# A change to a kernel

A Trainium2 kernel in raw Bass. Each change is traced through the code before it is run; then its result is given, and at the end why.

## The inputs

From the reference program:

~~~python
D_MODEL = 1024
BATCH = 1
SEQ = 128
DEPTH = 1
DEC_BATCH = 1
DEC_SEQ = 512
PAST_LEN = 128
GRID_W = 64
ROPE_BASE = 10000.0
EPS = 1e-6
NEG_INF = -1e30
Q_BLOCK = 128
A_HEADS = 4
A_HEAD_DIM = 64
A_V_DIM = 2 * A_HEAD_DIM
A_WIDTH = A_HEADS * A_V_DIM
B_HEADS = 8
B_KV_HEADS = 2
B_GROUP = B_HEADS // B_KV_HEADS
B_HEAD_DIM = 64
B_WIDTH = B_HEADS * B_HEAD_DIM
WINDOW = 128
QA_COLS = A_HEADS * 2 * A_HEAD_DIM
KA_COLS = A_HEADS * 2 * A_HEAD_DIM
VA_COLS = A_WIDTH
QB_COLS = B_WIDTH
KB_COLS = B_KV_HEADS * B_HEAD_DIM
VB_COLS = B_KV_HEADS * B_HEAD_DIM
GATE_COLS = 2 * D_MODEL
IN_COLS = QA_COLS + KA_COLS + VA_COLS + QB_COLS + KB_COLS + VB_COLS + GATE_COLS
N_GROUPS = 4
EXPERTS_PER_GROUP = 8
N_EXPERTS = N_GROUPS * EXPERTS_PER_GROUP
TOP_K = 2
D_EXPERT = 512
MOE_BLOCK = 128
kernel_name = "hybrid_diffattn_swa_hmoe_dit_step"
_drawn_inputs = setup_inputs
def setup_inputs(seed: int = 0) -> dict:
    key = jax.random.key(seed)
    ks = iter(jax.random.split(key, 40))
    f = jnp.float32
    def nrm(shape, scale=1.0):
        return jax.random.normal(next(ks), shape, f) * scale
    def gain(shape):
        return 1.0 + nrm(shape, 0.05)
    D = D_MODEL
    return {
        'x_prompt': nrm((BATCH, SEQ, D)),
        'x_sample': nrm((DEC_BATCH, DEC_SEQ, D)),
        'c': nrm((DEC_BATCH, D)),
        'cache_diff_k': nrm((DEC_BATCH, DEPTH, PAST_LEN, A_HEADS, 2, A_HEAD_DIM)),
        'cache_diff_v': nrm((DEC_BATCH, DEPTH, PAST_LEN, A_HEADS, A_V_DIM)),
        'cache_swa_k': nrm((DEC_BATCH, DEPTH, PAST_LEN, B_KV_HEADS, B_HEAD_DIM)),
        'cache_swa_v': nrm((DEC_BATCH, DEPTH, PAST_LEN, B_KV_HEADS, B_HEAD_DIM)),
        'c_ctx': nrm((D,)),
        'w_ada': nrm((DEPTH, D, 6 * D), 0.5 * D ** -0.5),
        'b_ada': nrm((DEPTH, 6 * D), 0.01),
        'g_pre_mix': gain((DEPTH, D)),
        'g_post_mix': gain((DEPTH, D)),
        'g_pre_ffn': gain((DEPTH, D)),
        'g_post_ffn': gain((DEPTH, D)),
        'w_in': nrm((DEPTH, D, IN_COLS), D ** -0.5),
        'lam_q1': nrm((DEPTH, A_HEAD_DIM), 0.1),
        'lam_k1': nrm((DEPTH, A_HEAD_DIM), 0.1),
        'lam_q2': nrm((DEPTH, A_HEAD_DIM), 0.1),
        'lam_k2': nrm((DEPTH, A_HEAD_DIM), 0.1),
        'g_diff_head': gain((DEPTH, A_V_DIM)),
        'sink': nrm((DEPTH, B_HEADS), 0.5),
        'w_proj_a': nrm((DEPTH, A_WIDTH, D), A_WIDTH ** -0.5),
        'w_proj_b': nrm((DEPTH, B_WIDTH, D), B_WIDTH ** -0.5),
        'w_out': nrm((DEPTH, D, D), D ** -0.5),
        'w_router_group': nrm((DEPTH, D, N_GROUPS), D ** -0.5),
        'b_router_group': nrm((DEPTH, N_GROUPS), 0.01),
        'w_router_expert': nrm((DEPTH, D, N_EXPERTS), D ** -0.5),
        'b_router_expert': nrm((DEPTH, N_EXPERTS), 0.01),
        'w_e1': nrm((DEPTH, N_EXPERTS, D, D_EXPERT), D ** -0.5),
        'w_e3': nrm((DEPTH, N_EXPERTS, D, D_EXPERT), D ** -0.5),
        'w_e2': nrm((DEPTH, N_EXPERTS, D_EXPERT, D), D_EXPERT ** -0.5),
    }
def setup_inputs(seed=0):
    import zlib
    import numpy as np
    out = dict(_drawn_inputs(seed))
    spreads = {}
    factors = {'g_post_ffn': 3.918, 'lam_k2': 2.694, 'sink': 8.0, 'b_router_expert': 3.017}
    for name, (base, spread) in spreads.items():
        noise = np.random.default_rng([zlib.crc32(name.encode()), seed]).standard_normal(out[name].shape)
        drawn = base * np.exp(spread * noise) if base else spread * noise
        out[name] = __import__('jax').numpy.asarray(drawn.astype(out[name].dtype))
    for name, factor in factors.items():
        out[name] = (out[name] * factor).astype(out[name].dtype)
    return out
~~~

## The kernel

This version passes the check below. Parts that the changes do not touch are left out, as marked.

~~~python
from contextlib import ExitStack
import numpy as np
import concourse.bass as bass
from concourse import mybir
ALU = mybir.AluOpType
ACT = mybir.ActivationFunctionType
F32 = mybir.dt.float32
F32R = mybir.dt.float32r
BF16 = mybir.dt.bfloat16
I32 = mybir.dt.int32
U32 = mybir.dt.uint32
AX = mybir.AxisListType
# ... lines 13 to 17 left out
NT = TOK // P
# ... lines 19 to 28 left out
EPS = 1e-6
# ... lines 30 to 69 left out
    passes, met = [], {1: 0, 2: 0, 4: 0}
# ... lines 71 to 93 left out
        after, slot, n = min(freed)
# ... lines 95 to 98 left out
def build(nc, t):
# ... lines 100 to 115 left out
    with ExitStack() as ctx:
        def sem(name):
            return ctx.enter_context(nc.semaphore(name))
# ... lines 119 to 161 left out
        stat = at("stat", 64)
# ... lines 163 to 284 left out
        eps = at("eps", 1)
# ... lines 286 to 365 left out
        cs_done = ranks_made = sem("silu_c_done_or_experts_ranked")
        ada_mm = sem("ada_piece_done")
        ada_ev = sem("ada_rows_copied")
        ada_col = sem("ada_columns_made")
        mod_part = sem("modulation_part_done")
        fold_done = ids_mm = sem("fold_made_or_expert_numbers_summed")
        mod_done = sem("modulation_columns_done")
        sq_done = sem("x_squares_done")
        rstd_done = sem("x_rstd_done")
        xn_done = sem("x_normed")
        xt_done = sem("x_tile_transposed")
        hf_done = round_done = sem("h_slice_done_or_round_positions_ready")
        hh_done = ov_h1 = sem("h_hi_done_or_later_first_product_done")
        hl_done = ov_h3 = sem("h_lo_done_or_later_second_product_done")
        kc_tr = sem("cache_keys_transposed")
        kc_cp = s_taken = sem("output_columns_taken_or_cache_keys_copied")
        late_in = sem("late_inputs_landed")
        acc_free = sem("accumulator_evacuated")
        rope_b = gi_done = sem("rope_sin_part_done_or_gather_column_copied")
        rope_done = sem("rope_done")
        zt_done = sem("projection_transposed")
        zt_cp = sem("transposed_projection_copied")
        cache_in = kv_out = sem("caches_landed_or_new_kv_stored")
        gate_out = [sem(f"gates_tile{i}_stored") for i in range(NT)]
        ve_link = sem("vector_chain")
        po_link = sem("gpsimd_chain")
        ac_link = sem("scalar_chain")
        qk_hi = sem("query_key_hi_done")
        qk_lo = sem("query_key_lo_done")
        s_half = sem("first_map_scores_done")
        s_done = sem("scores_done")
        mx_done = sem("score_max_done")
        ex_done = sem("exp_done")
        pa_done = sem("probabilities_ready")
        pt_done = sem("probabilities_transposed")
        pt_dve = sem("transposes_copied_by_vector")
        pt_act = sem("transposes_copied_by_scalar")
        pv_done = sem("values_summed")
        o_cp = sem("attention_output_copied")
        o_ready = si_done = sem("attention_rows_ready_or_scatter_column_copied")
        oh_done = sem("attention_hi_done")
        ol_done = sem("attention_lo_done")
        b_tr = sem("modulation_transposed")
        b_cp = sem("modulation_transposed_copied")
        rt_mm = sem("shift_and_router_products_done")
        rt_cp = sem("router_products_copied")
        yrs = sem("merged_rstd_done")
        ysum = sem("merged_mean_squares")
        xsum = sem("x1_mean_squares")
        x1rs = sem("x1_rstd_done")
        h2_part = sem("h2_scaled")
        h2t_v = sem("last_h2_half_copied_by_vector")
        g_in = [sem(f"gate_slot{i}_landed") for i in range(GATE_SLOTS)]
        mod_out = sem("modulation_rows_stored")
        b_in = sem("modulation_rows_landed")
        g2_in = sem("last_gate_rows_landed")
        mix_done = sem("mix_part_or_gated_half_done")
        mt_done = sem("mix_transposed")
        mh_done = sem("mix_hi_done")
        ml_done = sem("mix_lo_done")
        x2_in = [sem(f"x_tile{i}_landed_again") for i in range(NT)]
        y_cp = sem("merged_rows_copied")
        x1_done = sem("x1_done")
        x1sq = sem("x1_squares_done")
        h2_done = sem("h2_rows_done")
        h2_out = sem("h2_stored")
        h2t_done = sem("h2_transposed")
        h2t_cp = sem("h2_transposed_copied")
        rl_done = sem("router_logits_done")
        r_exp_in = sem("router_exponents_ready")
        m_ready = sem("assignments_ready")
        pre_done = sem("positions_counted")
        oc_done = sem("slot_onehot_done")
        tab_mm = sem("slot_table_summed")
        tab_done = sem("slot_tables_ready")
        cnt_done = sem("largest_count_ready")
        moe_g = [sem(f"expert_rows{i}_gathered") for i in range(2)]
        moe_xt = sem("expert_rows_transposed")
        moe_xc = sem("expert_x_columns_copied")
        moe_mm = sem("expert_unit_done")
        moe_si = sem("expert_silu_done")
        moe_gp = sem("expert_product_done")
        moe_gt = sem("expert_product_transposed")
        moe_gc = sem("expert_g_columns_copied")
        moe_ya = sem("expert_y_copied_by_scalar")
        moe_yv = sem("expert_y_copied_by_vector")
        moe_sc = [sem(f"expert_y_scattered{i}") for i in range(2)]
        c_sum = sem("pair_summed")
        c_sq = sem("pair_squares_done")
        c_rs = sem("pair_rstd_done")
        c_out = sem("final_rows_ready")
        final_out = sem("y_zeros_or_final_rows_stored")
        all_scattered = sem("all_expert_rows_stored")
        row_dmas = sem("row_dmas_issued")
        lam_part = c_recip = sem("lambda_dots_or_pair_roots_done")
        lam_sum = last_weights = sem("lambda_inputs_or_last_weights_ready")
        lam_exp = r_exp = sem("lambda_or_router_exponentials_done")
        head_sum = sem("head_squares_summed")
        c_part = sem("pair_parts_done")
        c_gate = sem("pair_gated")
# ... lines 466 to 532 left out
        before = [sum(1 for n in range(NU) if n % RAW_MIX == s) for s in range(RAW_MIX)] + [1] * 8
# ... lines 534 to 692 left out
        def _(po):
            chain = [0]
            def link(ins):
                chain[0] += 1
                ins.then_inc(po_link, 1)
                po.wait_ge(po_link, chain[0])
# ... lines 699 to 706 left out
            link(po.memset(eps[:, :], EPS))
# ... lines 708 to 723 left out
            def rsqrt(out, in_, n, scale):
                link(po.tensor_scalar(out, in_, scale, EPS, ALU.mult, ALU.add))
# ... lines 726 to 728 left out
            rsqrt(stat[:, 8:8 + NT], stat[:, 0:NT], NT, 1.0 / D).then_inc(rstd_done, 1)
# ... lines 730 to 772 left out
                                                           z[:, n, :, 32 - 32 * hf_:64 - 32 * hf_], s, ALU.mult)
                        else:
                            nh = 2 if c == 4 else 8
                            z = zs[:, i, 0:nh * HD].rearrange("p (h d) -> p h d", h=nh)
                            o = rt[:, b, 0:nh * HD].rearrange("p (h d) -> p h d", h=nh)
                            for hf_ in range(2):
                                s = S[:, 32 * hf_:32 * hf_ + 32].unsqueeze(1).broadcast_to([P, nh, 32])
                                ins = po.tensor_tensor(o[:, :, 32 * hf_:32 * hf_ + 32],
                                                       z[:, :, 32 - 32 * hf_:64 - 32 * hf_], s, ALU.mult)
                        ins.then_inc(rope_b, 1)
                        rope_no += 1
                if c >= 5:
                    for i in range(NT):
                        po.wait_ge(acc_free, 5 * c + i + 1)
                        po.dma_start(gates_d[i * P:(i + 1) * P, (c - 5) * 512:(c - 4) * 512], zs[:, i, :]).then_inc(gate_out[i], 16)
            po.wait_ge(b_cp, 1)
            po.dma_start(mod_d.rearrange("r (k p) -> (r k) p", p=P), arow[0:64, 0:P]).then_inc(mod_out, 16)
            po.wait_ge(lam_part, 2)
            po.memset(lam[:, :], 0.0).then_inc(const_made, 1)
            for q in range(NOUT):
                if steps[last_step[q]][0] != "diff":
                    continue
                po.wait_ge(ex_done, EXC[last_step[q]])
                sums = map_sums[:, AH * q:AH * (q + 1)]
                link(po.tensor_tensor(stat[:, 28:32], sums, sums, ALU.mult))
                link(po.tensor_scalar(stat[:, 28:32], stat[:, 28:32], EPS, 0.0, ALU.mult, ALU.add))
                po.wait_ge(head_sum, AH * (1 + sum(1 for x in range(q) if steps[last_step[x]][0] == "diff")))
                link(po.tensor_scalar(stat[:, 24:28], stat[:, 16:20], 1.0 / AV, 0.0, ALU.mult, ALU.add))
                link(po.tensor_tensor(stat[:, 24:28], stat[:, 24:28], stat[:, 28:32], ALU.add))
                link(po.tensor_tensor(stat[:, 24:28], stat[:, 24:28], half[:, 0:AH], ALU.pow))
                o3 = orow[:, :].rearrange("p (h e) -> p h e", h=AH)
                po.tensor_tensor(o3, o3, stat[:, 24:28].unsqueeze(2).broadcast_to([P, AH, AV]), ALU.mult).then_inc(o_ready, 1)
            for m in range(4 * NT):
                g, i = m // NT, m % NT
                branch, n, slot = g % 2, g // 2, m % GATE_SLOTS
                if m == 0:
                    po.wait_ge(s_done, NDIFF)
                if g == 0:
                    po.wait_ge(gate_out[i], 64)
                if m == GATE_SLOTS:
                    po.wait_ge(pv_done, NSTEP)
                    po.wait_ge(mod_out, 16)
                    for r in range(6):
                        po.dma_start(br_v[:, r, :], mod_d[r].partition_broadcast(P)).then_inc(b_in, 16)
                if m >= GATE_SLOTS:
                    po.wait_ge(mix_done, m - GATE_SLOTS + 1)
                po.dma_start(gst[:, slot, :], gates_d[i * P:(i + 1) * P, branch * D + n * 512:branch * D + n * 512 + 512]).then_inc(g_in[slot], 16)
            for i in range(NT):
# ... lines 821 to 836 stand in the diff
            last_row, last_pair = po.to_reg(TOK - 1), po.to_reg(2 * TOK - 1)
            po.wait_ge(h2_out, 16 * NT)
            def gather(p):
                if p >= 1:
                    po.wait_ge(moe_xt, p)
                if p == 1:
                    po.wait_ge(pass_done, 3)
                po.sem_inc(row_dmas, 1)
                par = p % 2
                po.indirect_dma_start(out=xg[:, :], out_offset=None, in_=h2_d,
                                      in_offset=bass.IndirectOffsetOnAxis(pass_rows(tab_g, pass_g, p), 0),
                                      bounds_check=last_row, oob_is_err=False).then_inc(moe_g[par], 16)
            def scatter(p):
                par = p % 2
                po.wait_ge(moe_ya, p + 1)
                po.wait_ge(moe_yv, p + 1)
                po.sem_inc(row_dmas, 1)
                po.indirect_dma_start(out=y_d, out_offset=bass.IndirectOffsetOnAxis(pass_rows(tab_s, pass_s, p), 0),
                                      in_=ysb[:, :], in_offset=None,
                                      bounds_check=last_pair, oob_is_err=False).then_inc(moe_sc[par], 16)
            def last_slot_weights():
                po.wait_ge(g2_in, 48)
                po.sem_inc(row_dmas, 1)
                po.indirect_dma_start(out=last_slot_w[:, :], out_offset=None, in_=wk_d,
                                      in_offset=bass.IndirectOffsetOnAxis(pass_rows(tab_s, pass_s, NP - 1), 0),
                                      bounds_check=last_pair, oob_is_err=False).then_inc(g2_in, 16)
            po.wait_ge(tab_done, 1)
            po.wait_ge(final_out, 16)
            gather(0)
            po.wait_ge(tile_mm, 5 * NS)
            po.wait_ge(rt_mm, 1 + NT)
            for x in range(2):
                po.dma_start(g2[x], mod_d[6 + x].partition_broadcast(P)).then_inc(g2_in, 16)
            po.wait_ge(last_weights, 2)
            po.dma_start(wk_d.rearrange("(t p k) o -> p t (k o)", p=P, k=2), wk[:, :].rearrange("p (t k) -> p t k", k=2)).then_inc(g2_in, 16)
            gather(1)
            for p in range(NP - 1):
                if p + 2 < NP:
                    gather(p + 2)
                if p == 0:
                    last_slot_weights()
                scatter(p)
            for x in range(2):
                po.wait_ge(moe_sc[x], 16 * (N_PAR[x] - (x == LAST_PAR)))
            po.sem_inc(all_scattered, 1)
            def later_round(r):
                po.wait_ge(tab_done, r + 1)
# ... lines 884 to 914 left out
        def _(ac):
            chain = [0]
            def link(ins):
                chain[0] += 1
                ins.then_inc(ac_link, 1)
                ac.wait_ge(ac_link, chain[0])
# ... lines 921 to 952 left out
            for x, i in enumerate((0, 2, 4)):
# ... lines 954 to 956 left out
                ac.activation(squares_a[:, :], xrow[:, i, :], ACT.Square, accum_out=stat[:, i:i + 1]).then_inc(sq_done, 1)
            split_hi(0)
            ac.wait_ge(rstd_done, 1)
            for i in (0, 2, 4):
                ac.activation(xrow[:, i, :], xrow[:, i, :], ACT.Copy, scale=stat[:, 8 + i:9 + i]).then_inc(xn_done, 1)
# ... lines 962 to 989 left out
            for c in range(9):
                if c == 5:
                    ac.wait_ge(lam_sum, 1)
                    ac.activation(lamv[:, 2:4], lamv[:, 0:2], ACT.Exp).then_inc(lam_exp, 1)
# ... lines 994 to 1022 left out
            ac.activation(lamv[:, 6:7], lamv[:, 0:1], ACT.Exp)
            ac.wait_ge(b_tr, 1)
            ac.activation(arow[0:64, 0:P], bank(7)[0:64, 0:P], ACT.Copy).then_inc(b_cp, 1)
            def exponentials(i):
# ... lines 1027 to 1040 left out
                for m in range(2):
# ... lines 1042 to 1044 left out
                    ac.activation(e[:, m * w:(m + 1) * w], s_view(i)[:, m, :], ACT.Exp, bias=soft[:, 16 * b + m:16 * b + m + 1],
                                  accum_out=total).then_inc(ex_done, 1)
                if kind == "swa":
                    ac.activation(soft[:, 16 * b + 4:16 * b + 6], soft[:, 16 * b + 10:16 * b + 12], ACT.Exp).then_inc(ex_done, 1)
            exponentials(0)
            exponentials(1)
            for i in range(NSTEP):
                for q in range(NOUT):
                    if last_step[q] == i - 1 and steps[i - 1][0] == "diff":
                        ac.wait_ge(pv_done, i)
                        if q:
                            ac.wait_ge(pt_done, use_no[("o", q - 1, 0)] + 1)
                        ac.activation(orow[:, :], bank(7), ACT.Copy).then_inc(o_cp, 1)
                def copied(js):
                    for j in js:
                        g = groups(i)[j]
                        ac.wait_ge(pt_done, use_no[("p", i, j)] + 1)
                        if i >= 2:
                            ac.wait_ge(pv_done, i - 1)
                        a, w = (i % 2) * 1024 + 512 * j, len(g) * P
                        ac.activation(pt[:, a:a + w], bank(column_bank(i, j))[:, 0:w], ACT.Copy).then_inc(pt_act, 1)
                copied([j for j in range(len(groups(i))) if copier(i, j) == "act"])
                for q in flush.get(i, []):
                    if q < TAKEN:
                        attention_take(ac, q)
                if i + 2 < NSTEP:
                    exponentials(i + 2)
                for q in flush.get(i, []):
                    attention_hi(ac, q)
                if 1 <= i < 6:
                    if i == 1:
                        ac.wait_ge(tile_mm, 5 * 18)
                    qk_high(7 + i)
                if i in half_steps:
                    x = half_steps.index(i)
                    split_hi_half(18 + x // 2, x % 2)
            for q in flush.get(NSTEP, []):
                attention_hi(ac, q)
            for x in range(20, 24):
                split_hi(x)
            for m in range(2 * NT):
                ac.wait_ge(mt_done, m + 1)
                i, j = m // 2, m % 2
                ac.activation(ah[:, 4 * j:4 * j + 4, i * P:(i + 1) * P], bank(5 + m % 3).rearrange("p (k n) -> p k n", k=4), ACT.Copy).then_inc(mh_done, 1)
            split_hi(24)
            def merged_rows(n, i):
                ac.wait_ge(tile_mm, 5 * (23 + 2 * n) + i + 1)
                if n + i:
# ... lines 1093 to 1098 stand in the diff
                    ac.wait_ge(x1sq, i)
                ac.activation(pt[:, 1024:2048], xrow[:, i, :], ACT.Square, scale=1.0 / 32, accum_out=stat[:, 32 + i:33 + i]).then_inc(x1sq, 1)
            def h2_columns(i):
                for j in range(2 if i < NT - 1 else 1):
                    ac.wait_ge(h2t_done, 2 * i + j + 1)
                    if i >= 2:
                        ac.wait_ge(rt_mm, 1 + i - 1)
                    ac.activation(h2T_v[i % 2][:, j * 512:j * 512 + 512], bank(h2_bank(i, j)), ACT.Copy).then_inc(h2t_cp, 1)
# ... lines 1107 to 1112 stand in the diff
                merged_rows(1, i)
                if 0 < i < NT - 1:
                    x1_squares(i - 1)
            def logit_rows(i):
                ac.wait_ge(rt_mm, 1 + i + 1)
# ... lines 1118 to 1135 stand in the diff
                par = p % 2
                ac.wait_ge(moe_xt, p + 1)
                ac.activation(expert_xT[:, par * D:(par + 1) * D], bank(0, 2), ACT.Copy).then_inc(moe_xc, 1)
            def silu(p):
                ac.wait_ge(moe_mm, unit_end(p, 1, 1))
                if p:
                    ac.wait_ge(moe_gp, p)
                ac.activation(gsil[:, :], bank(2), ACT.Silu).then_inc(moe_si, 1)
            def y_half(p):
                par = p % 2
                ac.wait_ge(moe_mm, unit_end(p, 2, 1))
                if p:
                    ac.wait_ge(moe_sc[1 - par], 16 * ((p + 1) // 2))
                ac.activation(ysb[:, 0:512], bank(5), ACT.Copy).then_inc(moe_ya, 1)
            def first_part(i, again):
                ac.wait_ge(x_in[i], 32 + 16 * again)
                if not again and i == 0:
                    ac.wait_ge(last_weights, 2)
                y0 = raw_pair(i)[:, 0:D]
                ac.activation(y0, y0, ACT.Copy, scale=wk[:, 2 * i:2 * i + 1]).then_inc(c_part, 1)
            x_columns_copied(0)
            for p in range(NP):
                silu(p)
                if p + 1 < NP:
                    x_columns_copied(p + 1)
                y_half(p)
            def later_round(r):
                with ac.Fori(0, NE) as e:
                    n = ac.snap(e + (NE * (r - 1) + 1))
                    ac.wait_ge(moe_xt, n + NP)
                    ac.activation(expert_xT[:, 0:D], bank(0, 2), ACT.Copy).then_inc(moe_xc, 1)
                    ac.wait_ge(ov_h1, n + KD)
                    ac.activation(gsil[:, :], bank(2), ACT.Silu).then_inc(moe_si, 1)
                    ac.wait_ge(moe_gt, n + NP)
                    ac.activation(gT[:, :], bank(4), ACT.Copy).then_inc(moe_gc, 1)
                    ac.wait_ge(moe_mm, n + N_UNITS)
                    ac.activation(ysb[:, 0:512], bank(5), ACT.Copy).then_inc(moe_ya, 1)
            def pair_root(i, again):
                n = NT * again + i
                if again:
                    ac.wait_ge(c_sum, n + 1)
                    rows_ = raw_pair(i)[:, 0:D]
                else:
                    ac.wait_ge(c_mm, 1 + i + 1)
                    rows_ = bank(SUM_BANK[i], 2)
                if n:
                    ac.wait_ge(c_sq, n)
                ac.activation(pt[:, 1024:2048], rows_, ACT.Square, scale=1.0 / 32, accum_out=stat[:, i:i + 1]).then_inc(c_sq, 1)
                ac.wait_ge(c_sq, n + 1)
                ac.activation(stat[:, 8 + i:9 + i], stat[:, i:i + 1], ACT.Sqrt, bias=eps[:, 0:1]).then_inc(c_rs, 1)
# ... lines 1186 to 1202 left out
        def _(pe):
# ... lines 1204 to 1443 left out
                            lambda k: ah[:, k, sl], lambda k: al[:, k, sl], True, True).then_inc(tile_mm, 1)
                    if g == 3 and i:
                        transpose_mix(i - 1)
            transpose_mix(NT - 1)
            for n in range(2):
                for u in range(2):
                    s = 22 + 2 * n + u
                    pe.wait_ge(lo_done, s + 1)
                    for i in range(NT):
                        if n == 0 and u == 0:
                            pe.wait_ge(mh_done, 2 * i + 2)
                            pe.wait_ge(ml_done, 2 * i + 2)
                        if n == 1 and u == 0:
                            pe.wait_ge(y_cp, i + 1)
                        sl = slice(i * P, (i + 1) * P)
                        product(bank(i), [(4 * u + kk, kk) for kk in range(4)], whi(s % HL), wlo(s % HL),
                                lambda k: ah[:, k, sl], lambda k: al[:, k, sl], u == 0, u == 1).then_inc(tile_mm, 1)
                    if n == 0 and u == 0:
                        shift = modc[:, :].rearrange("p (j s) -> p j s", s=2)
                        for k in range(KD):
                            ins = pe.matmul(bank(7)[0:NR, 0:2], wr_v[:, k, :], shift[:, 24 + k, :], start=(k == 0), stop=(k == KD - 1))
                        ins.then_inc(rt_mm, 1)
            def transpose_h2(i):
                pe.wait_ge(h2_part, i + 1)
                for j in range(2):
                    if i >= 2:
                        pe.wait_ge(h2t_cp, 2 * (i - 2) + j + 1)
                    elif i == 1:
                        pe.wait_ge(y_cp, 5 + j + 1)
                    for x in range(4):
                        k = 4 * j + x
                        ins = pe.transpose(bank(h2_bank(i, j))[:, x * P:(x + 1) * P], yr[:, i, k * P:(k + 1) * P], ident[:, :])
                    ins.then_inc(h2t_done, 1)
            def router(i):
                pe.wait_ge(h2t_cp, min(2 * i + 2, 2 * NT - 1))
                if i == NT - 1:
                    pe.wait_ge(h2t_v, 1)
                pe.wait_ge(rt_cp, i - 1) if i >= 2 else pe.wait_ge(y_cp, 8 + i)
                for k in range(KD):
                    ins = pe.matmul(bank(2 + i % 2)[0:NR, 0:P], wr_v[:, k, :], h2T_v[i % 2][:, k * P:(k + 1) * P], start=(k == 0), stop=(k == KD - 1))
                ins.then_inc(rt_mm, 1)
            def logits(i):
                pe.wait_ge(rt_cp, i + 1)
                pe.transpose(bank(7)[:, i * NR:(i + 1) * NR], rlT[:, i % 2 * P:(i % 2 + 1) * P], ident[0:NR, 0:NR]).then_inc(rl_done, 1)
            transpose_h2(0)
            transpose_h2(1)
            router(0)
# ... lines 1491 to 1502 stand in the diff
            pe.wait_ge(m_ready, 1)
            m3 = m16[:, :].rearrange("p (t e) -> p t e", t=NT)
            for i in range(NT):
                for a in range(i):
                    pe.matmul(bank(5)[:, i * NE:(i + 1) * NE], ones16[:, :], m3[:, a, :], start=(a == 0), stop=False)
                pe.matmul(bank(5)[:, i * NE:(i + 1) * NE], upper16[:, :], m3[:, i, :], start=(i == 0), stop=True)
            for a in range(NT):
                ins = pe.matmul(bank(5)[:, NT * NE:(NT + 1) * NE], ones16[:, :], m3[:, a, :], start=(a == 0), stop=(a == NT - 1))
            ins.then_inc(pre_done, 1)
            def slot_table(r):
                for x in range(2 * NT):
                    if x % NT == 0:
                        pe.wait_ge(oc_done, 2 * r + x // NT + 1)
                    ins = pe.matmul(bank(7)[:, 0:2 * NE], roc[:, x * P:(x + 1) * P], slot_val[:, x * 2 * NE:(x + 1) * 2 * NE], start=(x == 0), stop=(x == 2 * NT - 1))
                ins.then_inc(tab_mm, 1)
            slot_table(0)
            for h in range(2):
                for x in range(2 * NT):
                    a = x * 2 * NE + h * NE
                    ins = pe.matmul(bank(4)[0:NE, h * P:(h + 1) * P], slot_val[:, a:a + NE], roc[:, x * P:(x + 1) * P], start=(x == 0), stop=(x == 2 * NT - 1))
            ins.then_inc(tabt_mm, 1)
            pe.wait_ge(ranks_made, 2)
            pe.matmul(bank(6)[0:1, 2 * NE:2 * NE + RANKED], tokval[0:NE, 0:1], perm[0:NE, :], start=True, stop=True)
            pe.matmul(bank(6)[:, 0:2 * NE], ones_row[0:NE, :], excess[0:NE, :], start=True, stop=True).then_inc(ids_mm, 1)
            def pass_tables():
                pe.wait_ge(tabt_cp, 2)
                for n, first, step in ((1, 0, ALONE), (2, ALONE, PAIRS), (4, ALONE + 2 * PAIRS, QUADS)):
                    if not step:
                        continue
                    w, col = P // n, 64 + {1: 0, 2: ALONE, 4: ALONE + PAIRS}[n]
                    for x in range(n):
                        for h in range(2):
                            ins = pe.matmul(bank(7)[x * w:(x + 1) * w, col:col + step], tabT[0:NE, h * P:h * P + w], perm[0:NE, first + x * step:first + (x + 1) * step],
                                            start=(h == 0), stop=(h == 1))
                ins.then_inc(pass_mm, 1)
            xg_v = xg[:, :].rearrange("p (q k) -> p k q", k=KD)
            gp_v = gprod[:, :].rearrange("p (q k) -> p k q", k=4)
            def rows_transposed():
                for k in range(KD):
                    ins = pe.transpose(bank(k // 4)[:, (k % 4) * P:(k % 4 + 1) * P], xg_v[:, k, :], ident[:, :])
                return ins
            def g_transposed():
                for k in range(4):
                    ins = pe.transpose(bank(4)[:, k * P:(k + 1) * P], gp_v[:, k, :], ident[:, :])
                return ins
            def up_half(out, u, par, slots):
                n = max(2, len(slots))
# ... lines 1550 to 1658 left out
        def _(ve):
            chain = [0]
            def link(ins):
                chain[0] += 1
                ins.then_inc(ve_link, 1)
                ve.wait_ge(ve_link, chain[0])
# ... lines 1665 to 1715 left out
            for x, i in enumerate((1, 3)):
# ... lines 1717 to 1719 left out
                ve.tensor_tensor_reduce(squares_v[:, :], xrow[:, i, :], xrow[:, i, :], 1.0, 0.0, ALU.mult, ALU.add, stat[:, i:i + 1]).then_inc(sq_v, 1)
            ve.wait_ge(rstd_done, 1)
            for i in (1, 3):
                ve.tensor_scalar(xrow[:, i, :], xrow[:, i, :], stat[:, 8 + i:9 + i], None, ALU.mult).then_inc(xn_v, 1)
# ... lines 1724 to 1832 left out
            def combine(i):
# ... lines 1834 to 1836 left out
                if kind == "diff":
                    link(ve.reciprocal(so[:, 6:7], so[:, 3:4]))
# ... lines 1839 to 1842 left out
                else:
# ... lines 1844 to 1846 left out
                    ve.reciprocal(r8, so[:, 2:4]).then_inc(pa_done, 1)
# ... lines 1848 to 1856 left out
            def head_squares(q):
                ve.wait_ge(o_cp, q + 1)
                for h in range(AH):
                    a = orow[:, h * AV:(h + 1) * AV]
                    ve.tensor_tensor_reduce(osq[:, h * AV:(h + 1) * AV], a, a, 1.0, 0.0, ALU.mult, ALU.add, stat[:, 16 + h:17 + h]).then_inc(head_sum, 1)
# ... lines 1862 to 1884 left out
                    if last_step[q] == i - 1 and steps[i - 1][0] == "diff":
                        head_squares(q)
                if i + 3 < NSTEP:
                    maximum(i + 3)
                for q in flush.get(i - 1, []):
                    attention_lo(ve, q)
                if 1 <= i < 6:
                    qk_low(7 + i)
                if i - 1 in half_steps:
                    x = half_steps.index(i - 1)
                    split_lo_half(18 + x // 2, x % 2)
            output(NOUT - 1)
            for q in flush.get(NSTEP, []):
                attention_lo(ve, q)
            def mix_low(i):
                for m in range(2 * i, 2 * i + 2):
                    j = m % 2
                    ve.wait_ge(mh_done, m + 1)
                    d = (slice(None), slice(4 * j, 4 * j + 4), slice(i * P, (i + 1) * P))
                    ve.tensor_tensor(al[d], bank(5 + m % 3).rearrange("p (k n) -> p k n", k=4), ah[d].bitcast(F32), ALU.subtract).then_inc(ml_done, 1)
            split_lo(20)
            for g in range(4):
                for i in range(NT):
                    m, n = 5 * g + i, g // 2
                    ve.wait_ge(tile_mm, 5 * (18 + g) + i + 1)
                    ve.wait_ge(g_in[m % GATE_SLOTS], 16 * (m // GATE_SLOTS + 1))
                    if m == 0:
                        ve.wait_ge(oh_done, NOUT)
                        ve.wait_ge(ol_done, NOUT)
                    dst = xrow[:, i, n * 512:n * 512 + 512]
                    if g % 2 == 0:
                        ve.tensor_tensor(dst, bank(i), gst[:, m % GATE_SLOTS, :], ALU.mult).then_inc(mix_done, 1)
                    else:
                        ve.wait_ge(mix_done, m)
                        link(ve.tensor_tensor(mtmp, bank(i), gst[:, m % GATE_SLOTS, :], ALU.mult))
                        ve.tensor_tensor(dst, dst, mtmp, ALU.add).then_inc(mix_done, 1)
                    if g == 3 and i:
                        mix_low(i - 1)
                if g < 3:
                    split_lo(21 + g)
            mix_low(NT - 1)
            split_lo(24)
            split_lo(25)
            ve.wait_ge(b_in, 16 * 6)
            def gated(n, i):
                ve.wait_ge(y_cp, 5 * n + i + 1)
                half_row = yr[:, i, n * 512:n * 512 + 512]
# ... lines 1932 to 1938 stand in the diff
            def mean_square(i):
                ve.wait_ge(x1sq, i + 1)
# ... lines 1941 to 1951 stand in the diff
                ve.tensor_tensor(yr[:, i, :], yr[:, i, :], br_v[:, 4 + min(i, 1), :], ALU.add).then_inc(h2_done, 1)
            merged_mean_square(0)
            for i in range(NT):
                gated(1, i)
# ... lines 1956 to 1968 stand in the diff
            ve.tensor_copy(h2T_v[(NT - 1) % 2][:, 512:1024], bank(h2_bank(NT - 1, 1))).then_inc(h2t_v, 1)
            for i in range(2, NT):
                shifted_h(i)
            ve.wait_ge(rl_done, NT)
            L = rL[:, :].rearrange("p (t n) -> p t n", t=NT)
            link(ve.tensor_tensor(L, bank(7)[:, 0:NT * NR].rearrange("p (t n) -> p t n", t=NT), br[:, :].unsqueeze(1).broadcast_to([P, NT, NR]), ALU.add))
            def s5(x):
                return rsm[:, x * NT:(x + 1) * NT]
            def wide(a, n):
                return a.unsqueeze(2).broadcast_to([P, NT, n])
            E3 = rex[:, :].rearrange("p (t n) -> p t n", t=NT)
            T1 = rt1.rearrange("p (t n) -> p t n", t=NT)
            T2 = rt2.rearrange("p (t n) -> p t n", t=NT)
            LE = rle[:, :].rearrange("p (t n) -> p t n", t=NT)
            OH = [o.rearrange("p (t n) -> p t n", t=NT) for o in oh]
            io = iota32[:, :].unsqueeze(1).broadcast_to([P, NT, NE])
            def first_of(onehot, vals, best, n, at_):
                link(ve.tensor_tensor(T1[:, :, 0:n], vals, wide(best, n), ALU.not_equal))
                link(ve.scalar_tensor_tensor(T1[:, :, 0:n], T1[:, :, 0:n], 64.0, io[:, :, 0:n], ALU.mult, ALU.add))
                link(ve.tensor_reduce(at_, T1[:, :, 0:n], AX.X, ALU.min))
                link(ve.tensor_tensor(onehot, io[:, :, 0:n], wide(at_, n), ALU.is_equal))
            link(ve.reduce_max(s5(0), L[:, :, 0:NG], AX.X))
            link(ve.tensor_tensor(E3[:, :, 0:NG], L[:, :, 0:NG], wide(s5(0), NG), ALU.subtract))
            first_of(T2[:, :, 0:NG], L[:, :, 0:NG], s5(0), NG, s5(1))
            link(ve.tensor_scalar(T2[:, :, 0:NG], T2[:, :, 0:NG], 1.0, -NEG, ALU.subtract, ALU.mult))
            link(ve.tensor_tensor(LE.rearrange("p t (g e) -> p t g e", g=NG), L[:, :, NG:NR].rearrange("p t (g e) -> p t g e", g=NG),
                                  T2[:, :, 0:NG].unsqueeze(3).broadcast_to([P, NT, NG, EPG]), ALU.add))
            link(ve.reduce_max(s5(2), LE, AX.X))
            first_of(OH[0], LE, s5(2), NE, s5(3))
            link(ve.scalar_tensor_tensor(LE, OH[0], 2 * NEG, LE, ALU.mult, ALU.add))
            link(ve.reduce_max(s5(4), LE, AX.X))
            first_of(OH[1], LE, s5(4), NE, s5(5))
            ve.tensor_tensor(m16[:, :], oh[0], oh[1], ALU.add).then_inc(m_ready, 1)
            every = ohw[:, :].rearrange("p (k t n) -> p k t n", k=2, t=NT)
            value = slot_val[:, :].rearrange("p (k t h n) -> p k t h n", k=2, t=NT, h=2)
            link(ve.tensor_tensor(value[:, :, :, 0, :], every, tokval[:, 0:2].unsqueeze(2).unsqueeze(3).broadcast_to([P, 2, NT, NE]), ALU.mult))
            link(ve.tensor_tensor(value[:, :, :, 1, :], every, tokval[:, 2:2 + NT].unsqueeze(1).unsqueeze(3).broadcast_to([P, 2, NT, NE]), ALU.mult))
            ve.wait_ge(pre_done, 1)
            taken = rtw[:, :].rearrange("p (k n) -> p k n", k=2)
            link(ve.tensor_tensor(taken, ohw[:, :].rearrange("p (k n) -> p k n", k=2), bank(5)[:, 0:NT * NE].unsqueeze(1).broadcast_to([P, 2, NT * NE]), ALU.mult))
            link(ve.tensor_reduce(slot_pos[:, :], rtw[:, :].rearrange("p (x n) -> p x n", n=NE), AX.X, ALU.add))
            def slot_table(r, pos):
                for k in range(2):
                    ve.tensor_tensor(roc[:, k * NT * P:(k + 1) * NT * P].rearrange("p (t n) -> p t n", t=NT), cidx[:, :].unsqueeze(1).broadcast_to([P, NT, P]),
                                     pos[:, k * NT:(k + 1) * NT].unsqueeze(2).broadcast_to([P, NT, P]), ALU.is_equal).then_inc(oc_done, 1)
                ve.wait_ge(tab_mm, r + 1)
                link(ve.tensor_scalar(table_low[:, :], bank(7)[:, 0:NE], -1.0, None, ALU.add))
# ... lines 2016 to 2045 left out
            link(ve.reciprocal(wk_v[:, :, 0], s5(6)))
# ... lines 2047 to 2117 left out
            def final_rows(i, again):
                n = NT * again + i
                ve.wait_ge(c_rs, n + 1)
                ve.reciprocal(stat[:, 8 + i:9 + i], stat[:, 8 + i:9 + i]).then_inc(c_recip, 1)
# ... lines 2122 to 2124 left out
                ve.scalar_tensor_tensor(raw_pair(i)[:, 0:D], raw_pair(i)[:, D:2 * D], stat[:, 8 + i:9 + i], xrow[:, i, :], ALU.mult, ALU.add).then_inc(c_out, 1)
# ... lines 2126 to 2173 left out
~~~

## The check

Each version is built for the chip and then run in the instruction-level simulator with its race detector on. The run must end, and the outputs must be finite and agree with the reference within bounds. A version can fail by a data race, a semaphore race, a deadlock, NaN or inf, wrong values, a read of memory that it has not written, or a refusal by the build. The simulator fills memory that was never written with NaN and refuses most reads of bytes that still belong to an earlier tile.

## Change 1, to the kernel above

~~~diff
--- before.py
+++ after.py
@@ -821,16 +821,16 @@
                 po.wait_ge(mt_done, 2 * i + 2)
                 po.dma_start(xrow[:, i, :], x_src[i]).then_inc(x2_in[i], 16)
             def merged_root(i):
-                po.wait_ge(ysum, i + 1)
+                po.wait_ge(ysum, 1 + i + 1)
                 po.tensor_tensor(stat[:, 8 + i:9 + i], stat[:, i:i + 1], half[:, 0:1], ALU.pow).then_inc(yrs, 1)
             def x1_root(i):
                 po.wait_ge(xsum, i + 1)
                 po.tensor_tensor(stat[:, 40 + i:41 + i], stat[:, 32 + i:33 + i], half[:, 0:1], ALU.pow).then_inc(x1rs, 1)
             merged_root(0)
             for i in range(1, NT):
-                merged_root(i)
+                if i < NT - 1:
+                    merged_root(i)
                 x1_root(i - 1)
-            x1_root(NT - 1)
             po.wait_ge(h2_done, NT)
             link(po.memset(xg[:, :], 0.0))
             link(po.memset(last_slot_w[:, :], 0.0))
@@ -1093,6 +1093,14 @@
                     ac.wait_ge(y_cp, 5 * n + i)
                 link(ac.activation(yr[:, i, n * 512:n * 512 + 512], bank(i), ACT.Copy))
                 ac.activation(osq[:, :], bank(i), ACT.Square, scale=1.0 / 32, accum_out=stat[:, 48 + 5 * n + i:49 + 5 * n + i]).then_inc(y_cp, 1)
+            def last_merged_root():
+                i = NT - 1
+                ac.wait_ge(y_cp, 10)
+                ac.activation(stat[:, 8 + i:9 + i], stat[:, 53 + i:54 + i], ACT.Sqrt, bias=stat[:, 48 + i:49 + i]).then_inc(yrs, 1)
+            def last_x1_root():
+                i = NT - 1
+                ac.wait_ge(x1sq, NT)
+                ac.activation(stat[:, 40 + i:41 + i], stat[:, 32 + i:33 + i], ACT.Sqrt, bias=eps[:, 0:1]).then_inc(x1rs, 1)
             def x1_squares(i):
                 ac.wait_ge(x1_done, i + 1)
                 if i:
@@ -1107,6 +1115,7 @@
             for i in range(NT):
                 merged_rows(0, i)
             split_hi(25)
+            ac.activation(stat[:, 60:61], eps[:, 0:1], ACT.Sqrt, bias=eps[:, 0:1])
             ac.wait_ge(rt_mm, 1)
             link(ac.activation(shl[0:NR, :], bank(7)[0:NR, 0:2], ACT.Copy))
             for i in range(NT):
@@ -1118,18 +1127,22 @@
                 if i >= 2:
                     ac.wait_ge(rl_done, i - 1)
                 ac.activation(rlT[:, i % 2 * P:(i % 2 + 1) * P], bank(2 + i % 2)[0:NR, 0:P], ACT.Identity, bias=shl[0:NR, min(i, 1):min(i, 1) + 1]).then_inc(rt_cp, 1)
+            ac.wait_ge(ysum, 1)
+            last_merged_root()
             h2_columns(0)
             x1_squares(NT - 2)
             h2_columns(1)
             logit_rows(0)
             h2_columns(2)
             x1_squares(NT - 1)
+            last_x1_root()
             logit_rows(1)
+            h2_columns(3)
             logit_rows(2)
-            h2_columns(3)
             h2_columns(NT - 1)
             logit_rows(3)
             logit_rows(NT - 1)
+            ac.activation(stat[:, 60:61], eps[:, 0:1], ACT.Exp)
             ac.wait_ge(r_exp_in, 1)
             ac.activation(rex[:, :], rex[:, :], ACT.Exp).then_inc(r_exp, 1)
             def x_columns_copied(p):
@@ -1491,12 +1504,12 @@
             transpose_h2(2)
             router(1)
             logits(0)
+            transpose_h2(3)
             router(2)
             logits(1)
-            transpose_h2(3)
+            router(3)
+            transpose_h2(4)
             logits(2)
-            transpose_h2(4)
-            router(3)
             router(4)
             logits(3)
             logits(4)
@@ -1932,7 +1945,8 @@
                 ve.tensor_tensor(half_row, half_row, br_v[:, min(i, 1), n * 512:n * 512 + 512], ALU.mult).then_inc(mix_done, 1)
             for i in range(NT):
                 gated(0, i)
-            link(ve.tensor_scalar(stat[:, 48:53], stat[:, 48:53], EPS, None, ALU.add))
+            ve.tensor_scalar(stat[:, 48:53], stat[:, 48:53], EPS, None, ALU.add).then_inc(ysum, 1)
+            ve.wait_ge(ysum, 1)
             def merged_mean_square(i):
                 ve.wait_ge(y_cp, 5 + i + 1)
                 ve.tensor_tensor(stat[:, i:i + 1], stat[:, 48 + i:49 + i], stat[:, 53 + i:54 + i], ALU.add).then_inc(ysum, 1)
@@ -1941,11 +1955,15 @@
                 ve.tensor_scalar(stat[:, 32 + i:33 + i], stat[:, 32 + i:33 + i], EPS, None, ALU.add).then_inc(xsum, 1)
             def new_x(i):
                 ve.wait_ge(yrs, i + 1)
+                if i == NT - 1:
+                    link(ve.reciprocal(stat[:, 8 + i:9 + i], stat[:, 8 + i:9 + i]))
                 ve.wait_ge(x2_in[i], 16)
                 ve.wait_ge(mix_done, 4 * NT + NT + i + 1)
                 ve.scalar_tensor_tensor(xrow[:, i, :], yr[:, i, :], stat[:, 8 + i:9 + i], xrow[:, i, :], ALU.mult, ALU.add).then_inc(x1_done, 1)
             def scaled_h(i):
                 ve.wait_ge(x1rs, i + 1)
+                if i == NT - 1:
+                    link(ve.reciprocal(stat[:, 40 + i:41 + i], stat[:, 40 + i:41 + i]))
                 ve.scalar_tensor_tensor(yr[:, i, :], xrow[:, i, :], stat[:, 40 + i:41 + i], br_v[:, 2 + min(i, 1), :], ALU.mult, ALU.mult).then_inc(h2_part, 1)
             def shifted_h(i):
                 ve.wait_ge(h2t_done, 2 * i + 2)
@@ -1956,13 +1974,12 @@
                 if i:
                     mean_square(i - 1)
                 new_x(i)
-                if i + 1 < NT:
+                if i + 1 < NT - 1:
                     merged_mean_square(i + 1)
                 if i:
                     scaled_h(i - 1)
-            mean_square(NT - 1)
+            scaled_h(NT - 1)
             shifted_h(0)
-            scaled_h(NT - 1)
             shifted_h(1)
             ve.wait_ge(h2t_done, 2 * NT)
             ve.wait_ge(rt_mm, 1 + NT - 2)
~~~

### Trace

1. The hunks, in order.
- Pool roots: `merged_root` waits `ysum` one higher and runs for i=0..3; `x1_root` runs for 0..3. Semaphores `ysum`, `yrs`, `xsum`, `x1rs`; stat columns 8..11 and 40..43.
- Scalar helpers: `last_merged_root` reads stat 57 and 52, writes stat 12, increments `yrs`. `last_x1_root` reads stat 36 and eps, writes stat 44, increments `x1rs`.
- Scalar after `split_hi(25)`: Sqrt of eps into stat 60.
- Scalar tail: a `ysum` wait and the two new roots; `h2_columns(3)` moves before `logit_rows(2)`; Exp of eps into stat 60.
- PE: `transpose_h2(3)` before `router(2)`; `router(3)` and `transpose_h2(4)` before `logits(2)`.
- Vector: the EPS add on stat 48:53 increments `ysum`.
- Vector: `new_x(4)` and `scaled_h(4)` first take a reciprocal of stat 12 and stat 44.
- Vector loop: `merged_mean_square` runs for 0..3, `mean_square(4)` is removed, and `scaled_h(4)` precedes `shifted_h(0)`.

2. `ysum` counts. The EPS add makes 1, and `merged_mean_square(0..3)` make 2..5. Pool waits `1 + i + 1`, which is 2, 3, 4, 5. Does each wait name its own column? Value 2 is stat 0, value 5 is stat 3, and Vector is the only printed incrementer. The scalar wait for 1 names the EPS add. These counts close.

3. Values of the last merged root. Stat 52 holds tile 4's first-half mean square plus EPS, covered by `ysum` >= 1. Stat 57 is the accumulator output of `merged_rows(1, 4)`, whose `y_cp` increment is the 10th; `ac.wait_ge(y_cp, 10)` covers it. Sqrt(stat57 + stat52), then Vector's linked reciprocal, gives the rstd. The bias is a [P,1] SBUF operand, legal on this engine. Vector reaches the reciprocal after `ve.wait_ge(yrs, 5)`. Four Pool increments plus one scalar increment make 5, so that wait needs them all.

4. Who can meet the earlier `yrs` waits? Producers are now Pool, `...ALU.pow).then_inc(yrs, 1)` for i=0..3, and ScalarE, `bias=stat[:, 48 + i:49 + i]).then_inc(yrs, 1)`, once. Vector waits `yrs` >= i+1.
- i=0..2: ScalarE reaches its root only after loop trip i=3, where `x1_squares(2)` waits `x1_done` >= 3. That is `new_x(2)`, which is behind `yrs` >= 3. The scalar increment therefore follows the first three Pool increments, and those waits close.
- i=3: `ve.wait_ge(yrs, 4)` is meant for Pool's `merged_root(3)`. Must that increment come before the scalar one?

5. Pool's side: `merged_root(3)` needs `ysum` >= 5. This comes from `merged_mean_square(3)`, issued in Vector trip i=2 after `new_x(2)`.
The scalar side needs `x1_done` >= 3, then `x1sq` waits on itself, then `merged_rows(1, 4)` with `tile_mm` >= 5*25+5 = 130 and its own `y_cp`. It then needs `ysum` >= 1 and `y_cp` >= 10. The PE products feeding count 130 wait on `lo_done` and, for u=0, `y_cp`; neither is downstream of `merged_root(3)`. The wait for `ysum` is 1, not 5, and even 5 would not show that Pool had finished.
So after `new_x(2)` there are two unordered branches: Vector's mean square, then Pool's pow; and ScalarE's squares, copies and Sqrt. Either may supply the fourth increment.

6. Consequence at `new_x(3)`. With Pool's three increments plus the scalar one, the value is 4 while stat 11 has not been written by `merged_root(3)`. Vector then reads `stat[:, 11:12]` as its scale. Does another wait before that read cover the Pool write? `x2_in[3]` comes from Pool DMAs issued before the root functions, and `mix_done` is Vector's own count. Pool's `x1_root(2)` comes after `merged_root(3)` in Pool's loop, but Vector waits for `x1rs` >= 3 only in `scaled_h(2)`, after `new_x(3)`. Nothing closes it, so the wait can be met by different increments.

7. Same question for `x1rs`. Pool supplies 0..3 and ScalarE supplies the last. `scaled_h(3)` waits 4. Pool's `x1_root(3)` waits `xsum` >= 4, from `mean_square(3)`. ScalarE's increment needs `x1sq` >= 5, from `x1_squares(4)`, gated by `x1_done` >= 5. `new_x(4)` follows `mean_square(3)` on Vector, but that does not show Pool's pow finished. ScalarE's intervening `h2_columns(2)` reaches only `h2_part` 3, hence `x1rs` >= 3. A full-row Square stands between, which makes a bad timing unlikely, but no semaphore orders the two increments. It is a second instance, later in the program.

8. Deadlock in the reordered PE and scalar tails? `transpose_h2(3)` needs `h2_part` 4 and `h2t_cp` 3 and 4. `scaled_h(3)` follows `new_x(4)`; `mean_square(3)` needs `x1sq` 4, which ScalarE makes after `h2_columns(0)`. ScalarE then needs `rt_mm` 2 for `logit_rows(0)`, h2 transposes 0..2, `x1_done` 5, and `rt_mm` 3 for `logit_rows(1)`. `router(1)` precedes `transpose_h2(3)` on PE, so this closes.
`router(2)` needs `h2t_cp` 6 and `rt_cp` 1. `h2_columns(3)` needs `rt_mm` 3. `router(3)` needs `h2t_cp` 8 and `rt_cp` 2. `transpose_h2(4)` needs `h2_part` 5, after the last x1 root. `logit_rows(2)` waits `rl_done` 1 from `logits(0)`. `h2_columns(4)` needs `rt_mm` 4 and `h2t_done` 9. All are supplied; no cycle appears.

9. Buffer reuse there. `h2T_v[1]` is overwritten by `h2_columns(3)` after `rt_mm` >= 3, meaning `router(1)` has finished; `h2T_v[0]` by tile 4 after `rt_mm` >= 4. Vector's final half copy waits `rt_mm` >= 4 as well. Logit banks 2 and 3 alternate: `router(3)` waits `rt_cp` 2, so bank 3 is free. The body of `h2_bank` is left out, but `transpose_h2` retains its `h2t_cp` waits two tiles back.

10. Last x1 root. Stat 36 is covered by `x1sq` >= 5. Eps was memset through `link`, before Pool's `rstd_done`, which ScalarE has waited for. Sqrt(mean + eps) and a linked reciprocal match the old pow value. Removing `mean_square(4)` leaves `xsum` at 4, and Pool waits at most 4. The stat 60 writes are inside the 64 columns and no printed line reads them.

11. Weighing. Counts, arithmetic and progress hold. The first fault met is `ve.wait_ge(yrs, 4)`, open to either Pool's fourth increment or ScalarE's, with no edge between them; the `x1rs` wait for 4 repeats it. The unprotected read of stat 11 follows from the same ambiguous wait, so the semaphore is the root. The simulated timing might keep the intended order, but the ordering is missing on every schedule. The forecast is a semaphore race on `yrs`.

Verdict before the run: it fails with a semaphore race (chance of passing: 7 in 100).

### Result

The version failed with a semaphore race.

~~~text
SemaphoreRace: Activation (I-2786) increments semaphore 184:merged_rstd_done from 4 to 5 and is not ordered after DVE (I-9711)'s wait for it >= 4, which can be met by Pool (I-1650) (incremented it to 4) and also by this update: on hardware the wait may pass after either.
~~~

## Trying a fix

Step 5 found this: semaphore 184 is `yrs`, Activation I-2786 is `last_merged_root`, Pool I-1650 is `merged_root(3)`, and DVE I-9711 is `ve.wait_ge(yrs, 4)`. ScalarE must wait for Pool's four increments first. Step 7's `x1rs` slip needs the same wait.

~~~diff
--- before.py
+++ after.py
@@ -1096,8 +1096,10 @@
             def last_merged_root():
                 i = NT - 1
+                ac.wait_ge(yrs, i)
                 ac.wait_ge(y_cp, 10)
                 ac.activation(stat[:, 8 + i:9 + i], stat[:, 53 + i:54 + i], ACT.Sqrt, bias=stat[:, 48 + i:49 + i]).then_inc(yrs, 1)
             def last_x1_root():
                 i = NT - 1
+                ac.wait_ge(x1rs, i)
                 ac.wait_ge(x1sq, NT)
                 ac.activation(stat[:, 40 + i:41 + i], stat[:, 32 + i:33 + i], ACT.Sqrt, bias=eps[:, 0:1]).then_inc(x1rs, 1)
~~~

Each scalar increment now follows the four Pool increments that Vector's wait for 4 counts. The new risk is deadlock, but `merged_root(3)` needs only `new_x(2)` and `y_cp` 9, and `x1_root(3)` needs `mean_square(3)`, with `x1sq` 4 made earlier. Neither needs the increment held back. No total changes. A fault hidden in the reordered PE tail or in a left-out line, such as `h2_bank`, is the remaining doubt. Chance of passing: 88 in 100.

The patched version passed the check.

The check passed, so the `yrs` fault is gone, here cured by order; the patched version was not run on a chip. The pass does not prove the `x1rs` wait needed, as no run tested it alone. The patch gives up the overlap of each ScalarE Sqrt with Pool's fourth root. "ScalarE must wait for Pool's four increments first" is too strong: order after Vector's wait, or a separate semaphore, would also do.

## Why change 1 failed

The rule: an increment that a wait did not count is safe when it is ordered after that wait, or after the increments that the wait counted. It races only when it is ordered after neither. Before the change Pool alone made all five increments of `yrs` and all five of `x1rs`.

A chip could be harmed. The Trainium skill's overview says engines run in parallel and synchronize only through semaphores. If the Sqrt finished before Pool's pow, Vector could scale tile 3 by a stale `stat[:, 11:12]`. That order is not run, and its likelihood is unclear.

The trace in hindsight. Steps 4 to 6 decided it: two producers of `yrs`, the two branches after `new_x(2)`, and the wait for 4 open to either increment.

Recounted: `ysum` reaches 5, `tile_mm` 5*25+5 = 130, the merged columns are 52, 57 and 12, and the router counts in steps 8 and 9 agree.

Step 7's second fault, on `x1rs` >= 4, follows from the code but was not reported. The patched version orders it as well. It keeps the new PE and ScalarE order, the Sqrt with reciprocal and the `ysum` counts, so those doubts are settled for the check. Step 9 left the body of `h2_bank` open; the pass shows no fault there under the patched order.

To carry over. When one item of a counted series moves to another engine but keeps incrementing the same semaphore, check that its increment is ordered after every lower wait on that semaphore or after the increments which that wait counts, especially for the item just before it, and not only that the total is right.
